# A change to a kernel

A Trainium2 kernel in raw Bass. Each change is traced through the code before it is run; then its result is given, and at the end why.

## The inputs

From the reference program:

~~~python
D_MODEL = 1024
BATCH = 1
SEQ = 512
DEPTH = 1
ATTN_HEAD_DIM = 64
ATTN_WIDTH = D_MODEL // 2
ATTN_HEADS = ATTN_WIDTH // ATTN_HEAD_DIM
GLA_HEADS = 4
GLA_VAL_WIDTH = D_MODEL // 2
GLA_KEY_WIDTH = GLA_VAL_WIDTH // 2
GLA_DK = GLA_KEY_WIDTH // GLA_HEADS
GLA_DV = GLA_VAL_WIDTH // GLA_HEADS
GLA_GATE_RANK = 16
GLA_TAU = 16.0
GLA_CHUNK = 64
MIX_WIDTH = ATTN_WIDTH + GLA_VAL_WIDTH
IN_SPLITS = (ATTN_WIDTH, ATTN_WIDTH, ATTN_WIDTH,
             GLA_KEY_WIDTH, GLA_KEY_WIDTH, GLA_VAL_WIDTH, GLA_VAL_WIDTH, 2 * GLA_GATE_RANK)
IN_WIDTH = sum(IN_SPLITS)
DILATED_BRANCHES = ((128, 1), (512, 4), (2048, 16))
HALF_SPAN = 64
T5_BUCKETS = 32
T5_MAX_DISTANCE = 1024
NEG_INF = -1e30
N_EXPERTS = 32
TOP_K = 4
D_FF = D_MODEL
SWIGLU_LIMIT = 7.0
SWIGLU_ALPHA = 1.702
MOE_BLOCK = 128
NORM_EPS = 1e-5
kernel_name = "hybrid_dilated_attn_gla_moe_encoder"
_drawn_inputs = setup_inputs
def setup_inputs(seed: int = 0) -> dict:
    key = jax.random.key(seed)
    ks = jax.random.split(key, 20)
    f32 = jnp.float32
    nrm = lambda k, shape, s: jax.random.normal(k, shape, f32) * s
    return {
        "x": nrm(ks[0], (BATCH, SEQ, D_MODEL), 1.0),
        "norm1_g": 1.0 + nrm(ks[1], (DEPTH, D_MODEL), 0.02),
        "w_in": nrm(ks[2], (DEPTH, D_MODEL, IN_WIDTH), D_MODEL ** -0.5),
        "rel_bias": nrm(ks[3], (T5_BUCKETS, ATTN_HEADS), 0.5),
        "gla_wg_fwd": nrm(ks[4], (DEPTH, GLA_GATE_RANK, GLA_KEY_WIDTH), GLA_GATE_RANK ** -0.5),
        "gla_bg_fwd": nrm(ks[5], (DEPTH, GLA_KEY_WIDTH), 0.1),
        "gla_wg_bwd": nrm(ks[6], (DEPTH, GLA_GATE_RANK, GLA_KEY_WIDTH), GLA_GATE_RANK ** -0.5),
        "gla_bg_bwd": nrm(ks[7], (DEPTH, GLA_KEY_WIDTH), 0.1),
        "gla_norm_g": 1.0 + nrm(ks[8], (DEPTH, GLA_VAL_WIDTH), 0.02),
        "w_out": nrm(ks[9], (DEPTH, MIX_WIDTH, D_MODEL), MIX_WIDTH ** -0.5),
        "norm2_g": 1.0 + nrm(ks[10], (DEPTH, D_MODEL), 0.02),
        "router_w": nrm(ks[11], (DEPTH, D_MODEL, N_EXPERTS), D_MODEL ** -0.5),
        "router_b": nrm(ks[12], (DEPTH, N_EXPERTS), 0.01),
        "moe_w1": nrm(ks[13], (DEPTH, N_EXPERTS, D_MODEL, 2 * D_FF), D_MODEL ** -0.5),
        "moe_b1": nrm(ks[14], (DEPTH, N_EXPERTS, 2 * D_FF), 0.01),
        "moe_w2": nrm(ks[15], (DEPTH, N_EXPERTS, D_FF, D_MODEL), D_FF ** -0.5),
        "moe_b2": nrm(ks[16], (DEPTH, N_EXPERTS, D_MODEL), 0.01),
        "final_g": 1.0 + nrm(ks[17], (D_MODEL,), 0.02),
    }
def setup_inputs(seed=0):
    import zlib
    import numpy as np
    out = dict(_drawn_inputs(seed))
    spreads = {}
    factors = {'moe_b1': 8.0, 'moe_b2': 8.0, 'final_g': 2.874}
    for name, (base, spread) in spreads.items():
        noise = np.random.default_rng([zlib.crc32(name.encode()), seed]).standard_normal(out[name].shape)
        drawn = base * np.exp(spread * noise) if base else spread * noise
        out[name] = __import__('jax').numpy.asarray(drawn.astype(out[name].dtype))
    for name, factor in factors.items():
        out[name] = (out[name] * factor).astype(out[name].dtype)
    return out
~~~

## The kernel

This version passes the check below. Parts that the changes do not touch are left out, as marked.

~~~python
from contextlib import ExitStack
import numpy as np
import concourse.bass as bass
from concourse import mybir
F32 = mybir.dt.float32
I32 = mybir.dt.int32
U32 = mybir.dt.uint32
ALU = mybir.AluOpType
ACT = mybir.ActivationFunctionType
AX = mybir.AxisListType
P = 128
D, SEQ = 1024, 512
NT, NK = SEQ // P, D // P
HA, DH = 8, 64
NP = HA // 2
HG, DK, DV = 4, 64, 128
CH = 64
NCH = SEQ // CH
RANK, TAU = 16, 16.0
IN_W = 3104
OFF_AQ, OFF_AK, OFF_AV, OFF_GQK, OFF_GV, OFF_GO, OFF_GZ = 0, 512, 1024, 1536, 2048, 2560, 3072
EPS = 1e-5
E, TOPK, FF = 32, 4, 1024
NF = FF // P
LIMIT, ALPHA = 7.0, 1.702
SLOTS = 96
MAXB = E + SEQ * TOPK // SLOTS
COLS = MAXB + 2
GR = 32
NG = SLOTS // GR
NJ = P // GR
THR = (SEQ - 1) // SLOTS
PAD = 4096
NEG = -1e30
REL = 1024
TW = SEQ + 3 * P
CI, CU, CO, CIO, CTH = 0, 128, 256, 384, 480
NCF = CTH + THR
CSEL = 0
CTK = CSEL + NG * P
CJ = CTK + NT * TOPK
NCL = CJ + 1
V1, V2, VB, VG, NV = 0, 8, 16, 20, 24
# ... lines 44 to 71 left out
def pre_jobs():
    jobs = [(("vec",), "v"), (("rel", 0), "v"), (("rel", 1), "a")]
    jobs += [(("nT", k), "va"[k % 2]) for k in range(NK)]
    jobs += [(("gqk", c), "a") for c in range(4)]
    jobs += [(("gz",), "v")] + [(("gate", i), "v") for i in range(4)]
    jobs += [(("gv", t), "a") for t in range(NT)] + [(("go", t), "a") for t in range(NT)]
    jobs += [(("aqk", c), "a") for c in range(8)] + [(("av", t), "a") for t in range(NT)]
    jobs += [(("kst", i), "a") for i in range(4)]
    jobs += [(("ds", i, par), "v") for i in range(4) for par in ((1, 0) if i < 2 else (0, 1))]
    for t in range(NT):
        jobs += [(("at", t, par), "v") for par in range(2)]
        if t:
            jobs += [(("o", t - 1, par), "a") for par in range(2)]
    jobs += [(("o", NT - 1, par), "a") for par in range(2)]
    for i in range(NP + 2):
        if i < NP:
            jobs += [(("s", 2 * i + hh, t), "v") for t in range(NT) for hh in range(2)]
        if i == 0:
            jobs += [(("gT", h), "a") for h in range(HG)]
        if i >= 2:
            jobs += [(("pv", i - 2), "a")]
        if 1 <= i <= NP:
            jobs += [(("pt", 2 * i - 2 + hh, kb), "va"[kb % 2]) for hh in range(2) for kb in range(NT)]
    for t in range(NT + 2):
        if t < NT:
            jobs += [(("wo", t, n), "v") for n in range(2)]
# ... lines 98 to 103 left out
def encoder_block(nc, x, norm1_g, norm2_g, bg_f, bg_b, gla_g, w_in, rel_bias, wg_f, wg_b, w_out, router_w, router_b,
                  w1, b1, w2, b2, final_g, const_f, const_late, const_i, const_rel, out):
    ctx = ExitStack()
    def sem(name):
        return ctx.enter_context(nc.semaphore(name))
    ARENA = 24832
    FIXED = 28376
    arena = ctx.enter_context(nc.sbuf_tensor("arena", [P, ARENA], F32))
    fixed = ctx.enter_context(nc.sbuf_tensor("fixed", [P, FIXED], F32))
    def view(buf, at, *shape, parts=P, dt=F32):
        n = int(np.prod(shape))
        a = buf[0:parts, at:at + n]
        if dt is not F32:
            a = a.bitcast(dt)
        if len(shape) == 2:
            a = a.rearrange("p (a b) -> p a b", a=shape[0])
        if len(shape) == 3:
            a = a.rearrange("p (a b c) -> p a b c", a=shape[0], b=shape[1])
        if len(shape) == 4:
            a = a.rearrange("p (a b c d) -> p a b c d", a=shape[0], b=shape[1], c=shape[2])
        return a
    R = [4096 * i for i in range(7)]
# ... lines 126 to 131 left out
    KD, KS = view(arena, R[2], 4, 512), view(arena, R[2] + 2048, 4, 512)
    ST = view(arena, R[0], 4, NCH, DV)
    KN = view(arena, R[1], 4, NT, P)
    AB = view(arena, R[3], 4, 512)
    OS = view(arena, R[3] + 2048, NT, 512)
    WO = view(arena, R[4], NK, D)
    W1 = view(arena, 0, NK, 2 * FF)
    W2 = view(arena, R[4], NF, D)
    at = 0
    def take(n):
        nonlocal at
        at += n
        return at - n
    o_x, o_nt, o_qk, o_av = take(4096), take(4096), take(4096), take(2048)
    o_gqk, o_gv, o_go, o_zt = take(2048), take(2048), take(2048), take(512)
    o_t, o_a = take(4 * TW), take(2048)
    X = view(fixed, o_x, NT, D)
    NTt = view(fixed, o_nt, NK, SEQ)
    MIX = view(fixed, o_nt, NK, SEQ)
    XN = view(fixed, o_qk, NT, D)
    QK = view(fixed, o_qk, NK, SEQ)
    AV = view(fixed, o_av, NT, 512)
    SG = view(fixed, o_av, NT, 512)
    GQ, GK = view(fixed, o_gqk, 2, SEQ), view(fixed, o_gqk + 1024, 2, SEQ)
    GV, GO = view(fixed, o_gv, NT, 512), view(fixed, o_go, NT, 512)
    ZT = view(fixed, o_zt, SEQ, parts=32)
    LP = [view(fixed, o, NT, SEQ) for o in (o_gqk, o_gv, o_go, o_a)]
    PT = [view(arena, R[3] + 2048 * i, NT, SEQ) for i in range(2)]
    RELF = view(fixed, o_go, REL, parts=HA)
    OH = view(fixed, o_gv, REL, parts=33)
    TB = view(fixed, o_t, 4, TW)
    AO = view(fixed, o_a, NT, 512)
    HN = view(fixed, o_qk, NT, D)
    HT = view(fixed, o_gqk, 2, NK, P)
    OHT = view(fixed, o_gqk + 3584, NT, TOPK, E)
    OHV = view(fixed, o_nt + 512, NT, TOPK, E)
    MSEL = view(fixed, o_gqk + 4096, NT, E)
    RK = view(fixed, o_nt + 1152, NT, E)
    LG = view(fixed, o_gqk + 4224, NT, E)
    MX = view(fixed, o_gqk + 4352, NT, 8)
    IX = view(fixed, o_gqk + 4384, NT, 8, dt=U32)
    IXF = view(fixed, o_gqk + 4416, NT, 8)
    GT = view(fixed, o_nt + 1504, NT, TOPK)
    RA, SA, OV, CA = (view(fixed, o_nt + 1520 + 16 * i, NT * TOPK) for i in range(4))
    OVC = view(fixed, o_nt + 1584, NT * TOPK, THR)
    CMP = view(fixed, o_nt + 1664, E, THR)
    NB = view(fixed, o_nt + 1824, E)
    BE = view(fixed, o_nt + 1856, E)
    BS = view(fixed, o_nt + 1888, E)
    EF = view(fixed, o_nt + 1920, MAXB, parts=1)
    g4 = view(fixed, o_nt + 1984, NT, 1)
    EC = view(fixed, o_nt + 2048, MAXB, E, parts=1)
    GM = view(fixed, o_nt + 3800, NT, E)
    ONS = view(fixed, o_gqk + 2048, NT * TOPK, SLOTS)
    ONC = view(fixed, o_av, 2, NT * TOPK, COLS)
    T96 = view(fixed, o_av + 1760, 2, COLS, parts=SLOTS)
    XG = view(fixed, o_qk, D, parts=SLOTS)
    XT = view(fixed, o_qk + 1024, NK, SLOTS)
    HB = view(fixed, o_nt, NG, 2 * FF // NJ)
    SGM = view(fixed, o_nt + 1536, NG, FF // NJ)
    ACTV = view(fixed, o_nt + 2304, NG, FF // NJ)
    ATT = view(fixed, o_gqk, NG, 2, NJ, GR)
    YN = view(fixed, o_gqk + 768, NG, D // NJ)
    o_l = o_t + 2304
    CL = view(fixed, o_l, NCL)
    SID = view(fixed, o_l + NCL, NG, COLS, dt=I32)
    GAT = view(fixed, o_l + NCL + NG * COLS, NG, COLS)
    TOK = view(fixed, o_l + NCL + 2 * NG * COLS, COLS, parts=SLOTS, dt=I32)
    B1T = view(fixed, o_t, 2 * FF // NJ)
    B1Q = view(fixed, o_t + 512, 2 * FF // NJ)
    FG = view(fixed, o_a, D)
    CF = view(fixed, take(NCF), NCF)
    CIt = view(fixed, take(2 * P), 2 * P, dt=I32)
    VT = view(fixed, take(NV), NV)
    GI = view(fixed, take(1), 1, parts=SLOTS, dt=I32)
    SI = view(fixed, take(NG), NG, dt=I32)
    GTC = view(fixed, take(NG), NG)
    GMT = view(fixed, o_a + 1024, SEQ, parts=E)
    B2R = view(fixed, o_t + 1024, D, parts=E)
    EG = view(fixed, take(32), 4, NCH)
    st4 = view(fixed, take(NT), NT)
    st16 = view(fixed, take(16), NT, HG)
    mx4 = view(fixed, take(16), 4, NT)
    den4 = view(fixed, take(16), 4, NT)
    rden = view(fixed, take(16), 4, NT)
    EMAP = view(fixed, take(64), 64, parts=1, dt=I32)
    RB = view(fixed, take(E), E)
# ... lines 219 to 221 left out
    VRW = view(fixed, o_zt, P, parts=NV)
    RX = view(fixed, o_zt + 128, HA, parts=33)
    WGt = view(fixed, o_t + 3 * FF, 2, 256, parts=32)
    JUNK = view(fixed, o_a, D)
    SCM = view(fixed, o_a, 512)
    ident = CF[:, CI:CI + P]
    ones = CF[:, CO:CO + P]
    above = CF[:, CU:CU + P]
    bank = [ctx.enter_context(nc.psum_tensor(f"bank{i}", [P, 512], F32)) for i in range(8)]
    rel_d = nc.dram_tensor("rel_d", [HA, REL], F32)
    hn_d = nc.dram_tensor("hn_d", [SEQ, D], F32)
    sum_d = nc.dram_tensor("sum_d", [SEQ * NJ, D // NJ], F32)
    jobs = pre_jobs()
# ... lines 235 to 242 left out
    def bank_of(name):
        return bank[index[name] % 8]
    def wait_empty(eng, *names):
        most = {}
        for n in names:
            j = index[n]
            most[jobs[j][1]] = max(most.get(jobs[j][1], 0), emptied[j])
        for e, v in most.items():
            eng.wait_ge(bank_empty[e], v)
    def wait_full(eng, name):
        eng.wait_ge(bank_full, index[name] + 1)
# ... lines 254 to 257 left out
    s_tb = [sem(f"toeplitz{i}_loaded") for i in range(4)]
    s_ms = sem("pool_memset")
    ch_v, ch_a = sem("vector_chain"), sem("scalar_chain")
    s_sq, s_sd, s_xn = sem("squares_summed"), sem("root_taken"), sem("x_normalized")
    s_var = sem("variance_ready")
# ... lines 263 to 266 left out
    s_os = sem("gla_out_ready")
    s_rd, s_pn = sem("denominators_inverted"), sem("probs_normalized")
    s_p, s_neg = sem("probs_ready"), sem("row_max_ready")
# ... lines 270 to 290 left out
    PE_PER_BLOCK = NK + NF // 2
    LATE = 3
    STEPS = 9
# ... lines 294 to 296 left out
    def _(sp):
# ... lines 298 to 306 left out
        wait_full(sp, ("av", NT - 1))
        sp.dma_start(WO, w_out.rearrange("(k p) n -> p k n", p=P)).then_inc(s_wo, 16)
        wait_empty(sp, *[("gT", h) for h in range(HG)])
        for k in range(NK):
            if k == 3 * NK // 4:
                wait_full(sp, ("pv", NP - 1))
            sp.dma_start(W1[:, k, :], w1[0, k * P:(k + 1) * P, :]).then_inc(s_w1[k], 16)
        wait_empty(sp, ("s", HA - 1, NT - 1))
        sp.wait_ge(s_b1z, 1)
        sp.dma_start(B1Q[::GR, :], b1[0, :].rearrange("(j n) -> j n", j=NJ)).then_inc(s_b1, 16)
# ... lines 317 to 323 left out
        with sp.Fori(1, blocks) as g:
            e = sp.value_load(EMAP[0:1, bass.ds(g, 1)], min_val=0, max_val=E - 1)
            sp.wait_ge(s_b1p, g)
            sp.dma_start(B1Q[::GR, :], b1[bass.ds(e, 1), :].rearrange("e (j n) -> (e j) n", j=NJ)).then_inc(s_b1, 16)
            for k in range(NK):
                sp.wait_ge(s_used, PE_PER_BLOCK * g - PE_PER_BLOCK + k + 1)
# ... lines 330 to 349 left out
    def _(pe):
        done = [0]
        def begin(name):
            j = index[name]
            assert j == done[0], (name, jobs[done[0]])
            done[0] += 1
            if j >= 8:
                pe.wait_ge(bank_empty[jobs[j - 8][1]], emptied[j - 8])
            return bank[j % 8]
        def full(ins):
            ins.then_inc(bank_full, 1)
# ... lines 361 to 377 left out
        def features(name, w, c):
            b = begin(name)
            for k in range(NK):
                m = pe.matmul(b[:, :], w[:, k, c * P:(c + 1) * P], NTt[:, k, :], start=k == 0, stop=k == NK - 1)
            full(m)
        def tokens(name, w, t):
            b = begin(name)
            for k in range(NK):
                m = pe.matmul(b[:, :], NTt[:, k, t * P:(t + 1) * P], w[:, k, :], start=k == 0, stop=k == NK - 1)
            full(m)
# ... lines 388 to 408 left out
        pe.wait_ge(s_win["av"], 16)
        for t in range(NT):
            tokens(("av", t), win["av"], t)
        for i in range(4):
            pe.wait_ge(s_k, i + 1)
            b = begin(("kst", i))
            for t in range(NT):
# ... lines 416 to 429 left out
        def scores(t):
            for par in range(2):
                b = begin(("at", t, par))
                r = slice(DK * par, DK * par + DK)
                for fc in range(2):
                    for d in range(2):
                        i = 2 * d + fc
                        n = 2 * fc + d
                        m = pe.matmul(b[:, n * P:(n + 1) * P], KD[r, i, t * P:(t + 1) * P],
                                      QD[r, i, t * P:(t + 1) * P], start=True, stop=True)
                full(m)
        def gla_out(t):
            wait_empty(pe, ("at", t, 1))
            if t == 0:
                wait_empty(pe, ("ds", 3, 1))
            for par in range(2):
                b = begin(("o", t, par))
                r = slice(DK * par, DK * par + DK)
                for fc in range(2):
                    col = slice(fc * DV, (fc + 1) * DV)
                    h = 2 * fc + par
                    for d in range(2):
                        slot = 2 * fc + d
                        m = pe.matmul(b[:, col], AB[:, 2 * (t % 2) + par, slot * P:(slot + 1) * P],
                                      GV[:, t, h * DV:(h + 1) * DV], start=d == 0, stop=False, skip_group_check=True)
                    parts = [(d, half) for d in range(2) for half in range(2)
                             if (d, 2 * t + half) not in ((0, 0), (1, NCH - 1))]
                    for q, (d, half) in enumerate(parts):
                        i, n = 2 * d + fc, 2 * t + half
                        m = pe.matmul(b[CH * half:CH * half + CH, col], QD[r, i, n * CH:(n + 1) * CH],
                                      ST[r, i, n, :], start=False, stop=q == len(parts) - 1, skip_group_check=True)
                full(m)
        for t in range(NT):
            scores(t)
            if t:
                gla_out(t - 1)
        gla_out(NT - 1)
        for i in range(NP + 2):
            if i < NP:
                for t in range(NT):
                    for hh in range(2):
                        r = slice(DH * hh, DH * hh + DH)
                        b = begin(("s", 2 * i + hh, t))
                        full(pe.matmul(b[:, :], QK[r, i, t * P:(t + 1) * P], QK[r, NP + i, :],
                                       start=True, stop=True))
            if i == 0:
                for h in range(HG):
                    b = begin(("gT", h))
                    for t in range(NT):
                        if h == 0:
                            pe.wait_ge(s_os, t + 1)
                        m = pe.transpose(b[:, t * P:(t + 1) * P], OS[:, t, h * DV:(h + 1) * DV], ident)
                    full(m)
            if i >= 2:
                j = i - 2
                wait_empty(pe, *[("pt", 2 * j + hh, kb) for hh in range(2) for kb in range(NT)])
                b = begin(("pv", j))
                for kb in range(NT):
                    for hh in range(2):
                        h = 2 * j + hh
                        m = pe.matmul(b[DH * hh:DH * hh + DH, :], AV[:, kb, h * DH:(h + 1) * DH], PT[hh][:, kb, :],
                                      start=kb == 0, stop=kb == NT - 1)
                full(m)
            if 1 <= i <= NP:
                for hh in range(2):
                    h = 2 * i - 2 + hh
                    pe.wait_ge(s_pn, NT * h + NT)
                    for kb in range(NT):
                        b = begin(("pt", h, kb))
                        for t in range(NT):
                            m = pe.transpose(b[:, t * P:(t + 1) * P], LP[h % 4][:, t, kb * P:(kb + 1) * P], ident)
                        full(m)
        wait_empty(pe, ("pv", NP - 1), *[("gT", h) for h in range(HG)])
        pe.wait_ge(s_wo, 16)
        for t in range(NT + 2):
# ... lines 505 to 557 left out
        def x_transposes(n):
            pe.wait_ge(s_gath, n)
            for q in range(2):
                for c in range(4):
                    k = 4 * q + c
                    m = pe.transpose(bank[6 + q][:, c * SLOTS:(c + 1) * SLOTS], XG[:, k * P:(k + 1) * P],
                                     ident[0:SLOTS, 0:SLOTS])
                m.then_inc(s_xtp, 1)
        def hidden(r, k):
            for j in range(NJ):
                m = pe.matmul(bank[r][GR * j:GR * (j + 1), :], XT[:, k, GR * r:GR * (r + 1)],
                              W1[:, k, 512 * j:512 * (j + 1)], start=k == 0, stop=k == NK - 1)
            return m
        def product(r, f2):
            for c in range(2):
                for j in range(NJ):
                    m = pe.matmul(bank[3 + r // 2][GR * j:GR * (j + 1), 256 * (r % 2):256 * (r % 2 + 1)],
                                  ATT[:, r, c, f2, :], W2[:, 2 * f2 + c, 256 * j:256 * (j + 1)],
                                  start=f2 == 0 and c == 0 and r != 1, stop=f2 == NF // 2 - 1 and c == 1,
                                  skip_group_check=True)
            return m
# ... lines 579 to 597 left out
            def act_transposes(r):
                pe.wait_ge(s_act, NG * g + r + 1)
                for c in range(2):
                    m = pe.transpose(bank[r][:, c * P:(c + 1) * P], ACTV[:, r, c * P:(c + 1) * P], ident)
                m.then_inc(s_atp, 1)
# ... lines 603 to 625 left out
        for t in range(NT):
            for n in range(2):
                pe.matmul(bank[2 * t + n][:, :], GMT[:, t * P:(t + 1) * P], B2R[:, n * 512:(n + 1) * 512],
                          start=True, stop=True).then_inc(s_gb, 1)
    @block.gpsimd
    def _(pool):
# ... lines 632 to 638 left out
        pool.wait_ge(s_sq, NT)
        pool.memset(AO[:, 0:2, :], 1.0).then_inc(s_ms, 1)
        pool.wait_ge(s_ms, 3)
        pool.memset(AO[:, 0, bass.ds(0, NCH, CH)], 0.0).then_inc(s_ms, 1)
        pool.memset(AO[:, 1, bass.ds(CH - 1, NCH, CH)], 0.0).then_inc(s_ms, 1)
        wait_full(pool, ("aqk", 3))
        pool.memset(AB, 0.0).then_inc(s_zero, 1)
        for h in range(HA):
            pool.wait_ge(s_rd, h // 2 + 1)
            for t in range(NT):
                pool.tensor_scalar(LP[h % 4][:, t, :], LP[h % 4][:, t, :], rden[:, h % 4, t:t + 1], None,
                                   ALU.mult).then_inc(s_pn, 1)
        def hold(n):
            pool.tensor_tensor(held[:, 2 + n:3 + n], held[:, 0:1], held[:, 1:2], ALU.add)
        wait_empty(pool, ("s", HA - 1, NT - 1))
        pool.memset(B1Q, 0.0).then_inc(s_b1z, 1)
        last_token, last_row = (pool.to_reg(n - 1) for n in (SEQ, SEQ * NJ))
# ... lines 656 to 659 left out
        def gather(column, copied):
            pool.tensor_copy(GI, TOK[:, column]).then_inc(s_idx, 1)
            pool.wait_ge(s_idx, copied)
            hold(NG)
            pool.indirect_dma_start(out=XG, out_offset=None, in_=hn_d.ap(),
                                    in_offset=bass.IndirectOffsetOnAxis(GI, 0),
                                    bounds_check=last_token, oob_is_err=False).then_inc(s_gath, 16)
# ... lines 667 to 672 left out
        with pool.Fori(0, blocks) as g:
            pool.wait_ge(s_gath, 16 * g + 32)
            pool.wait_ge(s_xtp, 2 * g + 4)
            gather(bass.ds(g + 2, 1), 2 * g + 4)
            pool.tensor_copy(SI, SID[:, :, bass.ds(g, 1)].rearrange("p a b -> p (a b)")).then_inc(s_idx, 1)
            pool.wait_ge(s_idx, 2 * g + 5)
            for r in range(NG):
# ... lines 680 to 686 left out
    def _(act):
        chain = [0]
        def link(ins):
            chain[0] += 1
            ins.then_inc(ch_a, 1)
            act.wait_ge(ch_a, chain[0])
        def emptied_by(ins):
            ins.then_inc(bank_empty["a"], 1)
        def plain(name, dst, scale=1.0):
            wait_full(act, name)
            emptied_by(act.activation(dst, bank_of(name)[:, :], ACT.Copy, scale=scale))
# ... lines 698 to 723 left out
        for h in range(4):
            act.dma_start(TB[:, h, :], bass.AP(rel_d, h * REL, [[1, P], [1, TW]])).then_inc(s_tb[h], 16)
        for t in range(NT):
            plain(("gv", t), GV[:, t, :])
# ... lines 728 to 730 left out
        for t in range(NT):
            act.activation(SG[:, t, :], GO[:, t, :], ACT.Exp, scale=-1.0).then_inc(s_sge, 1)
        for i in range(4):
            act.wait_ge(s_b, i + 1)
            act.wait_ge(s_gd, i + 1)
            first = 0 if i >= 2 else CH - 1
            act.activation(EG[:, i, :], gB[:, i, bass.ds(first, NCH, CH)], ACT.Exp, scale=1.0 / TAU).then_inc(s_ex, 1)
            act.activation(QD[:, i, :], gB[:, i, :], ACT.Exp, scale=1.0 / TAU).then_inc(s_ex, 1)
            act.activation(KD[:, i, :], gB[:, i, :], ACT.Exp, scale=-1.0 / TAU).then_inc(s_ex, 1)
            act.activation(KS[:, i, :], KS[:, i, :], ACT.Exp, scale=1.0 / TAU).then_inc(s_ex, 1)
        for c in range(8):
            plain(("aqk", c), QK[:, c, :], 0.125 if c < 4 else 1.0)
# ... lines 743 to 745 left out
        for i in range(4):
            wait_full(act, ("kst", i))
            emptied_by(act.activation(KN[:, i, :, :], bank_of(("kst", i))[:, :].rearrange("p (a b) -> p a b", b=P), ACT.Copy))
        for t in range(NT):
            for par in range(2):
                wait_full(act, ("o", t, par))
                emptied_by(act.activation(OS[:, t, :].rearrange("p (f q e) -> p q f e", f=2, q=2)[:, par, :, :],
                                          bank_of(("o", t, par))[:, 0:256].rearrange("p (f e) -> p f e", f=2), ACT.Copy))
        act.wait_ge(s_var, 2)
        act.activation(st16, st16, ACT.Sqrt).then_inc(s_sd, 1)
        def probs(h):
            act.wait_ge(s_neg, h // 2 + 1)
            for t in range(NT):
                act.activation(LP[h % 4][:, t, :], LP[h % 4][:, t, :], ACT.Exp, bias=mx4[:, h % 4, t:t + 1],
                               accum_out=den4[:, h % 4, t:t + 1]).then_inc(s_p, 1)
            if h < 4:
                act.dma_start(TB[:, h, :], bass.AP(rel_d, (h + 4) * REL, [[1, P], [1, TW]])
                              ).then_inc(s_tb[h], 16)
        for i in range(NP + 2):
            if i == 0:
                for h in range(HG):
                    plain(("gT", h), MIX[:, 4 + h, :], VT[:, VG + h:VG + h + 1])
            for hh in range(2):
                if i < NP:
                    probs(2 * i + hh)
                if i >= 2 and hh == 0:
                    plain(("pv", i - 2), MIX[:, i - 2, :])
                if 1 <= i <= NP:
                    for kb in (1, 3):
                        plain(("pt", 2 * i - 2 + hh, kb), PT[hh][:, kb, :])
        wait_full(act, ("s", HA - 1, NT - 1))
        act.wait_ge(s_neg, NP)
        act.dma_start(RWs, router_w.rearrange("(k p) e -> p k e", p=P)).then_inc(s_rw, 16)
        act.dma_start(CL, const_late).then_inc(s_rw, 16)
        act.dma_start(RB, bass.AP(router_b.tensor, 0, [[0, P], [1, E]])).then_inc(s_rw, 16)
        def transposed(t):
            wait_full(act, ("hT", t, 1))
            emptied_by(act.activation(HT[:, t % 2, 4:8, :],
                                      bank_of(("hT", t, 1))[:, :].rearrange("p (a b) -> p a b", b=P), ACT.Copy))
        wait_full(act, ("pt", HA - 1, NT - 1))
        for t in range(NT):
            wait_empty(act, ("wo", t, 1))
            act.activation(JUNK, X[:, t, :], ACT.Square, accum_out=st4[:, t:t + 1]).then_inc(s_sq, 1)
            act.wait_ge(s_var, 3 + t)
            act.activation(st4[:, t:t + 1], st4[:, t:t + 1], ACT.Sqrt).then_inc(s_sd, 1)
            if t:
                transposed(t - 1)
# ... lines 793 to 796 left out
        act.wait_ge(s_exg, 1)
        act.activation(GT, GT, ACT.Exp).then_inc(s_exr, 1)
        wait_full(act, ("gmT",))
        emptied_by(act.activation(GMT, bank_of(("gmT",))[0:E, :], ACT.Copy))
        act.dma_start(FG, bass.AP(final_g.tensor, 0, [[0, P], [1, D]])).then_inc(s_fg, 16)
        act.wait_ge(s_emap, 1)
        blocks = act.value_load(EMAP[0:1, MAXB:MAXB + 1], min_val=E, max_val=MAXB)
        with act.Fori(0, blocks) as g:
            def sigmoid(r):
                act.wait_ge(s_gi, NG * g + r + 1)
                act.activation(SGM[:, r, :], HB[:, r, 0:512:2], ACT.Sigmoid, scale=ALPHA).then_inc(s_sig, 1)
            def transposed_act(r):
                act.wait_ge(s_atp, NG * g + r + 1)
                act.activation(ATT[:, r, :, :, :].rearrange("p c j t -> p (c j t)"),
                               bank[r][:, 0:256], ACT.Copy).then_inc(s_at, 1)
# ... lines 812 to 833 left out
    def _(v):
        chain = [0]
        def link(ins):
            chain[0] += 1
            ins.then_inc(ch_v, 1)
            v.wait_ge(ch_v, chain[0])
        def emptied_by(ins):
            ins.then_inc(bank_empty["v"], 1)
        def chunks(a):
            return a.rearrange("p (n c) -> p n c", c=CH)
        def bcast(a, n):
            return a.unsqueeze(len(a.shape)).to_broadcast([*a.shape, n])
        def inv_root(stat, n, nth, k):
            v.tensor_scalar(stat, stat, 1.0 / k, EPS, ALU.mult, ALU.add).then_inc(s_var, 1)
            v.wait_ge(s_sd, nth)
            link(v.reciprocal(stat, stat))
# ... lines 850 to 870 left out
        for i in range(4):
# ... lines 872 to 874 left out
            v.tensor_tensor_scan(gB[:, i, rev], AO[:, i // 2, rev], gA[:, i, rev], 0.0,
                                 ALU.mult, ALU.add).then_inc(s_b, 1)
            v.wait_ge(s_b, i + 1)
            first = 0 if i >= 2 else CH - 1
            v.tensor_tensor(chunks(KS[:, i, :]), bcast(gB[:, i, bass.ds(first, NCH, CH)], CH), chunks(gB[:, i, :]),
                            ALU.subtract).then_inc(s_gd, 1)
        for t in range(NT):
            v.wait_ge(s_sge, t + 1)
            link(v.tensor_scalar(SG[:, t, :], SG[:, t, :], 1.0, None, ALU.add))
            link(v.reciprocal(SG[:, t, :], SG[:, t, :]))
            v.tensor_tensor(GO[:, t, :], GO[:, t, :], SG[:, t, :], ALU.mult).then_inc(s_sgd, 1)
        wait_empty(v, ("gqk", 3))
        for i in range(4):
            v.wait_ge(s_ex, 4 * i + 4)
            v.tensor_tensor(KS[:, i, :], KS[:, i, :], GK[:, i % 2, :], ALU.mult).then_inc(s_k, 1)
            v.tensor_tensor(KD[:, i, :], KD[:, i, :], GK[:, i % 2, :], ALU.mult).then_inc(ch_v, 1)
            v.tensor_tensor(QD[:, i, :], QD[:, i, :], GQ[:, i % 2, :], ALU.mult).then_inc(ch_v, 1)
            chain[0] += 2
        v.wait_ge(ch_v, chain[0])
        for i in range(4):
            back = i >= 2
            wait_full(v, ("ds", i, 1 if back else 0))
            v.wait_ge(s_ex, 4 * i + 4)
# ... lines 898 to 908 left out
                else:
                    emptied_by(ins)
                    wait_empty(v, ("ds", i, n % 2))
        mask = CIt[:, 0:2 * P].rearrange("p (d c) -> p d c", d=2)
        v.wait_ge(s_zero, 1)
        for t in range(NT):
            for par in range(2):
# ... lines 916 to 922 left out
                    if fc == 0:
                        link(ins)
                emptied_by(ins)
        for t in range(NT):
            wait_empty(v, ("o", t, 1))
            link(v.tensor_tensor(AO[:, 2, :], OS[:, t, :], OS[:, t, :], ALU.mult))
            link(v.tensor_reduce(st16[:, t, :], AO[:, 2, :].rearrange("p (h e) -> p h e", h=HG), AX.X, ALU.add))
        inv_root(st16, 16, 2, DV)
        for t in range(NT):
            o3 = OS[:, t, :].rearrange("p (h e) -> p h e", h=HG)
            link(v.tensor_tensor(o3, o3, bcast(st16[:, t, :], DV), ALU.mult))
            v.tensor_tensor(OS[:, t, :], OS[:, t, :], GO[:, t, :], ALU.mult).then_inc(s_os, 1)
        for i in range(NP + 1):
            if i < NP:
                pair = slice(2 * (i % 2), 2 * (i % 2) + 2)
                for t in range(NT):
                    for h in (2 * i, 2 * i + 1):
                        if t == 0:
                            v.wait_ge(s_tb[h % 4], 16 * (h // 4 + 1))
                            if i >= 2:
                                wait_full(v, ("pt", h - 4, NT - 1))
                        wait_full(v, ("s", h, t))
                        emptied_by(v.tensor_tensor_reduce(
                            out=LP[h % 4][:, t, :], in0=bank_of(("s", h, t))[:, :],
                            in1=TB[:, h % 4, t * P:t * P + SEQ][:, ::-1], scale=1.0, scalar=-3.0e38,
                            op0=ALU.add, op1=ALU.max, accum_out=mx4[:, h % 4, t:t + 1]))
                wait_empty(v, ("s", 2 * i + 1, NT - 1))
                v.tensor_scalar(mx4[:, pair, :], mx4[:, pair, :], -1.0, None, ALU.mult).then_inc(s_neg, 1)
            if i >= 1:
                for hh in range(2):
                    h = 2 * i - 2 + hh
                    for kb in (0, 2):
                        wait_full(v, ("pt", h, kb))
                        if kb == 0 and hh == 0 and i >= 2:
                            wait_full(v, ("pv", i - 2))
                        emptied_by(v.tensor_copy(PT[hh][:, kb, :], bank_of(("pt", h, kb))[:, :]))
            if i < NP:
                v.wait_ge(s_p, 2 * NT * (i + 1))
                v.reciprocal(rden[:, pair, :], den4[:, pair, :]).then_inc(s_rd, 1)
        v.wait_ge(s_rw, 48)
        for k in range(NK):
            ins = v.tensor_scalar(RWs[:, k, :], RWs[:, k, :], VT[:, V2 + k:V2 + k + 1], None, ALU.mult)
        ins.then_inc(s_rw2, 1)
        io = CF[:, CIO:CIO + E]
        def top4(t):
            wait_full(v, ("lg", t))
            emptied_by(v.tensor_tensor(LG[:, t, :], bank_of(("lg", t))[:, 0:E], RB, ALU.add))
            wait_empty(v, ("lg", t))
            link(v.max(MX[:, t, :], LG[:, t, :]))
            link(v.max_index(IX[:, t, :], MX[:, t, :], LG[:, t, :]))
            link(v.tensor_copy(IXF[:, t, :], IX[:, t, :]))
            link(v.tensor_tensor(OHT[:, t, :, :], bcast(IXF[:, t, 0:TOPK], E),
                                 io.unsqueeze(1).to_broadcast([P, TOPK, E]), ALU.is_equal))
            v.tensor_reduce(MSEL[:, t, :], OHT[:, t, :, :].rearrange("p k e -> p e k"), AX.X, ALU.add).then_inc(s_dt, 1)
        for t in range(NT + 2):
            if t < NT:
# ... lines 979 to 984 left out
                inv_root(st4[:, t:t + 1], 1, 3 + t, D)
                v.tensor_scalar(HN[:, t, :], X[:, t, :], st4[:, t:t + 1], None, ALU.mult).then_inc(s_xn, 1)
            if t >= 2:
                top4(t - 2)
# ... lines 989 to 1005 left out
        def chosen(dst, by_expert):
            link(v.tensor_tensor(OHV, OHT, by_expert, ALU.mult))
            link(v.tensor_reduce(dst.rearrange("p (t k) -> p t k", t=NT), OHV, AX.X, ALU.add))
# ... lines 1009 to 1044 left out
        def gain(q):
            return bcast(VT[:, V2 + 4 * q:V2 + 4 * q + 4], SLOTS)
        def four(b):
            return b[:, 0:4 * SLOTS].rearrange("p (a b) -> p a b", a=4)
        def next_tokens(base, n):
            v.wait_ge(s_b1, n)
            for q in range(2):
                v.wait_ge(s_xtp, base + q + 1)
                v.tensor_tensor(XT[:, 4 * q:4 * q + 4, :], four(bank[6 + q]), gain(q), ALU.mult).then_inc(s_xt, 1)
            v.stream_shuffle(B1T, B1Q, [0] * GR).then_inc(s_b1p, 1)
# ... lines 1055 to 1057 left out
        before = chain[0]
        with v.Fori(0, blocks) as g:
            steps = [0]
            def step(ins):
                steps[0] += 1
                ins.then_inc(ch_v, 1)
                v.wait_ge(ch_v, STEPS * g + before + steps[0])
            v.wait_ge(s_xt, 2 * g + 2)
            v.wait_ge(s_b1p, g + 1)
            def clamp(r):
                if r < NG - 1:
                    v.wait_ge(s_hf, 2 * g + r + 1)
                else:
                    v.wait_ge(s_used, PE_PER_BLOCK * g + NK)
                z = HB[:, r, :]
                glu, lin = z[:, 0:512:2], z[:, 1:512:2]
                step(v.tensor_tensor(z, bank[r][:, :], B1T, ALU.add))
                v.tensor_scalar(glu, glu, LIMIT, None, ALU.min).then_inc(s_gi, 1)
                step(v.tensor_scalar(lin, lin, LIMIT, -LIMIT, ALU.min, ALU.max))
                v.wait_ge(s_gi, NG * g + r + 1)
                step(v.scalar_tensor_tensor(lin, lin, 1.0, glu, ALU.add, ALU.mult))
            def swiglu(r):
                v.wait_ge(s_sig, NG * g + r + 1)
                v.tensor_tensor(ACTV[:, r, :], HB[:, r, 1:512:2], SGM[:, r, :], ALU.mult).then_inc(s_act, 1)
# ... lines 1082 to 1089 left out
        def final_step(ins):
            sums[0] += 1
            ins.then_inc(s_sum, 1)
            v.wait_ge(s_sum, sums[0])
        def add_rows(t):
            v.wait_ge(s_yl[t], 16)
            for n in range(2):
                half = X[:, t, 512 * n:512 * (n + 1)]
                v.wait_ge(s_gb, 2 * t + n + 1)
                ins = v.tensor_tensor(half, bank[2 * t + n][:, :], half, ALU.add)
            ins.then_inc(s_acc, 1)
        def final_norm(t):
            v.wait_ge(s_sq, 2 * NT + t + 1)
            st = st4[:, t:t + 1]
            v.tensor_scalar(st, st, 1.0 / D, EPS, ALU.mult, ALU.add).then_inc(s_var, 1)
            v.wait_ge(s_sd, 7 + t)
            final_step(v.reciprocal(st, st))
            v.scalar_tensor_tensor(X[:, t, :], X[:, t, :], st, FG, ALU.mult, ALU.mult).then_inc(s_fin, 1)
# ... lines 1108 to 1114 left out
def kernel(**inputs):
# ... lines 1116 to 1130 left out
    args = [nc.dram_tensor(f"in_{n}", v.shape, mybir.dt.from_np(v.dtype), kind="ExternalInput").ap()
            for n, v in arrays.items()]
    args.append(nc.dram_tensor("out_y", (SEQ, D), F32, kind="ExternalOutput").ap())
# ... lines 1134 to 1137 left out
~~~

## The check

Each version is built for the chip and then run in the instruction-level simulator with its race detector on. The run must end, and the outputs must be finite and agree with the reference within bounds. A version can fail by a data race, a semaphore race, a deadlock, NaN or inf, wrong values, a read of memory that it has not written, or a refusal by the build. The simulator fills memory that was never written with NaN and refuses most reads of bytes that still belong to an earlier tile.

## Change 1, to the kernel above

~~~diff
--- before.py
+++ after.py
@@ -76,6 +76,7 @@
     jobs += [(("gz",), "v")] + [(("gate", i), "v") for i in range(4)]
     jobs += [(("gv", t), "a") for t in range(NT)] + [(("go", t), "a") for t in range(NT)]
     jobs += [(("aqk", c), "a") for c in range(8)] + [(("av", t), "a") for t in range(NT)]
+    jobs += [(("s", hh, t), "v") for t in range(NT) for hh in range(2)]
     jobs += [(("kst", i), "a") for i in range(4)]
     jobs += [(("ds", i, par), "v") for i in range(4) for par in ((1, 0) if i < 2 else (0, 1))]
     for t in range(NT):
@@ -83,15 +84,15 @@
         if t:
             jobs += [(("o", t - 1, par), "a") for par in range(2)]
     jobs += [(("o", NT - 1, par), "a") for par in range(2)]
-    for i in range(NP + 2):
+    for i in range(1, NP + 2):
         if i < NP:
             jobs += [(("s", 2 * i + hh, t), "v") for t in range(NT) for hh in range(2)]
-        if i == 0:
-            jobs += [(("gT", h), "a") for h in range(HG)]
         if i >= 2:
             jobs += [(("pv", i - 2), "a")]
-        if 1 <= i <= NP:
-            jobs += [(("pt", 2 * i - 2 + hh, kb), "va"[kb % 2]) for hh in range(2) for kb in range(NT)]
+        if i == 2:
+            jobs += [(("gT", h), "a") for h in range(HG)]
+        if i <= NP:
+            jobs += [(("pt", 2 * i - 2 + hh, kb), "vaaa"[kb]) for hh in range(2) for kb in range(NT)]
     for t in range(NT + 2):
         if t < NT:
             jobs += [(("wo", t, n), "v") for n in range(2)]
@@ -155,8 +156,8 @@
     GQ, GK = view(fixed, o_gqk, 2, SEQ), view(fixed, o_gqk + 1024, 2, SEQ)
     GV, GO = view(fixed, o_gv, NT, 512), view(fixed, o_go, NT, 512)
     ZT = view(fixed, o_zt, SEQ, parts=32)
-    LP = [view(fixed, o, NT, SEQ) for o in (o_gqk, o_gv, o_go, o_a)]
-    PT = [view(arena, R[3] + 2048 * i, NT, SEQ) for i in range(2)]
+    LP = [view(fixed, o, NT, SEQ) for o in (o_gqk, o_nt, o_gv, o_go, o_gqk, o_a, o_gv, o_go)]
+    PT = [view(arena, R[1] + 2048 * i, NT, SEQ) for i in range(2)]
     RELF = view(fixed, o_go, REL, parts=HA)
     OH = view(fixed, o_gv, REL, parts=33)
     TB = view(fixed, o_t, 4, TW)
@@ -307,8 +308,8 @@
         wait_full(sp, ("av", NT - 1))
         sp.dma_start(WO, w_out.rearrange("(k p) n -> p k n", p=P)).then_inc(s_wo, 16)
         wait_empty(sp, *[("gT", h) for h in range(HG)])
-        for k in range(NK):
-            if k == 3 * NK // 4:
+        for k in (0, 1, 4, 5, 6, 7, 2, 3):
+            if k == 2:
                 wait_full(sp, ("pv", NP - 1))
             sp.dma_start(W1[:, k, :], w1[0, k * P:(k + 1) * P, :]).then_inc(s_w1[k], 16)
         wait_empty(sp, ("s", HA - 1, NT - 1))
@@ -409,6 +410,14 @@
         pe.wait_ge(s_win["av"], 16)
         for t in range(NT):
             tokens(("av", t), win["av"], t)
+        def attention_scores(i):
+            for t in range(NT):
+                for hh in range(2):
+                    r = slice(DH * hh, DH * hh + DH)
+                    b = begin(("s", 2 * i + hh, t))
+                    full(pe.matmul(b[:, :], QK[r, i, t * P:(t + 1) * P], QK[r, NP + i, :], start=True, stop=True))
+        wait_empty(pe, ("aqk", 0), ("aqk", NP))
+        attention_scores(0)
         for i in range(4):
             pe.wait_ge(s_k, i + 1)
             b = begin(("kst", i))
@@ -464,22 +473,9 @@
             if t:
                 gla_out(t - 1)
         gla_out(NT - 1)
-        for i in range(NP + 2):
+        for i in range(1, NP + 2):
             if i < NP:
-                for t in range(NT):
-                    for hh in range(2):
-                        r = slice(DH * hh, DH * hh + DH)
-                        b = begin(("s", 2 * i + hh, t))
-                        full(pe.matmul(b[:, :], QK[r, i, t * P:(t + 1) * P], QK[r, NP + i, :],
-                                       start=True, stop=True))
-            if i == 0:
-                for h in range(HG):
-                    b = begin(("gT", h))
-                    for t in range(NT):
-                        if h == 0:
-                            pe.wait_ge(s_os, t + 1)
-                        m = pe.transpose(b[:, t * P:(t + 1) * P], OS[:, t, h * DV:(h + 1) * DV], ident)
-                    full(m)
+                attention_scores(i)
             if i >= 2:
                 j = i - 2
                 wait_empty(pe, *[("pt", 2 * j + hh, kb) for hh in range(2) for kb in range(NT)])
@@ -490,14 +486,22 @@
                         m = pe.matmul(b[DH * hh:DH * hh + DH, :], AV[:, kb, h * DH:(h + 1) * DH], PT[hh][:, kb, :],
                                       start=kb == 0, stop=kb == NT - 1)
                 full(m)
-            if 1 <= i <= NP:
+            if i == 2:
+                for h in range(HG):
+                    b = begin(("gT", h))
+                    for t in range(NT):
+                        if h == 0:
+                            pe.wait_ge(s_os, t + 1)
+                        m = pe.transpose(b[:, t * P:(t + 1) * P], OS[:, t, h * DV:(h + 1) * DV], ident)
+                    full(m)
+            if i <= NP:
                 for hh in range(2):
                     h = 2 * i - 2 + hh
                     pe.wait_ge(s_pn, NT * h + NT)
                     for kb in range(NT):
                         b = begin(("pt", h, kb))
                         for t in range(NT):
-                            m = pe.transpose(b[:, t * P:(t + 1) * P], LP[h % 4][:, t, kb * P:(kb + 1) * P], ident)
+                            m = pe.transpose(b[:, t * P:(t + 1) * P], LP[h][:, t, kb * P:(kb + 1) * P], ident)
                         full(m)
         wait_empty(pe, ("pv", NP - 1), *[("gT", h) for h in range(HG)])
         pe.wait_ge(s_wo, 16)
@@ -643,11 +647,6 @@
         pool.memset(AO[:, 1, bass.ds(CH - 1, NCH, CH)], 0.0).then_inc(s_ms, 1)
         wait_full(pool, ("aqk", 3))
         pool.memset(AB, 0.0).then_inc(s_zero, 1)
-        for h in range(HA):
-            pool.wait_ge(s_rd, h // 2 + 1)
-            for t in range(NT):
-                pool.tensor_scalar(LP[h % 4][:, t, :], LP[h % 4][:, t, :], rden[:, h % 4, t:t + 1], None,
-                                   ALU.mult).then_inc(s_pn, 1)
         def hold(n):
             pool.tensor_tensor(held[:, 2 + n:3 + n], held[:, 0:1], held[:, 1:2], ALU.add)
         wait_empty(pool, ("s", HA - 1, NT - 1))
@@ -746,32 +745,34 @@
         for i in range(4):
             wait_full(act, ("kst", i))
             emptied_by(act.activation(KN[:, i, :, :], bank_of(("kst", i))[:, :].rearrange("p (a b) -> p a b", b=P), ACT.Copy))
+        def probs(h):
+            act.wait_ge(s_neg, h // 2 + 1)
+            for t in range(NT):
+                act.activation(LP[h][:, t, :], LP[h][:, t, :], ACT.Exp, bias=mx4[:, h % 4, t:t + 1],
+                               accum_out=den4[:, h % 4, t:t + 1]).then_inc(s_p, 1)
+            if h < 4:
+                act.dma_start(TB[:, h, :], bass.AP(rel_d, (h + 4) * REL, [[1, P], [1, TW]])
+                              ).then_inc(s_tb[h], 16)
+        probs(0)
+        probs(1)
         for t in range(NT):
             for par in range(2):
                 wait_full(act, ("o", t, par))
                 emptied_by(act.activation(OS[:, t, :].rearrange("p (f q e) -> p q f e", f=2, q=2)[:, par, :, :],
                                           bank_of(("o", t, par))[:, 0:256].rearrange("p (f e) -> p f e", f=2), ACT.Copy))
-        act.wait_ge(s_var, 2)
-        act.activation(st16, st16, ACT.Sqrt).then_inc(s_sd, 1)
-        def probs(h):
-            act.wait_ge(s_neg, h // 2 + 1)
-            for t in range(NT):
-                act.activation(LP[h % 4][:, t, :], LP[h % 4][:, t, :], ACT.Exp, bias=mx4[:, h % 4, t:t + 1],
-                               accum_out=den4[:, h % 4, t:t + 1]).then_inc(s_p, 1)
-            if h < 4:
-                act.dma_start(TB[:, h, :], bass.AP(rel_d, (h + 4) * REL, [[1, P], [1, TW]])
-                              ).then_inc(s_tb[h], 16)
-        for i in range(NP + 2):
-            if i == 0:
-                for h in range(HG):
-                    plain(("gT", h), MIX[:, 4 + h, :], VT[:, VG + h:VG + h + 1])
+        for i in range(1, NP + 2):
             for hh in range(2):
                 if i < NP:
                     probs(2 * i + hh)
                 if i >= 2 and hh == 0:
                     plain(("pv", i - 2), MIX[:, i - 2, :])
-                if 1 <= i <= NP:
-                    for kb in (1, 3):
+                if i == 2 and hh == 0:
+                    act.wait_ge(s_var, 2)
+                    act.activation(st16, st16, ACT.Sqrt).then_inc(s_sd, 1)
+                    for h in range(HG):
+                        plain(("gT", h), MIX[:, 4 + h, :], VT[:, VG + h:VG + h + 1])
+                if i <= NP:
+                    for kb in range(1, NT):
                         plain(("pt", 2 * i - 2 + hh, kb), PT[hh][:, kb, :])
         wait_full(act, ("s", HA - 1, NT - 1))
         act.wait_ge(s_neg, NP)
@@ -891,6 +892,41 @@
             v.tensor_tensor(QD[:, i, :], QD[:, i, :], GQ[:, i % 2, :], ALU.mult).then_inc(ch_v, 1)
             chain[0] += 2
         v.wait_ge(ch_v, chain[0])
+        def logits(i):
+            pair = slice(2 * (i % 2), 2 * (i % 2) + 2)
+            for t in range(NT):
+                for h in (2 * i, 2 * i + 1):
+                    if t == 0:
+                        v.wait_ge(s_tb[h % 4], 16 * (h // 4 + 1))
+                        if i >= 2:
+                            wait_full(v, ("pt", h - 4, NT - 1))
+                    wait_full(v, ("s", h, t))
+                    emptied_by(v.tensor_tensor_reduce(
+                        out=LP[h][:, t, :], in0=bank_of(("s", h, t))[:, :],
+                        in1=TB[:, h % 4, t * P:t * P + SEQ][:, ::-1], scale=1.0, scalar=-3.0e38,
+                        op0=ALU.add, op1=ALU.max, accum_out=mx4[:, h % 4, t:t + 1]))
+            wait_empty(v, ("s", 2 * i + 1, NT - 1))
+            v.tensor_scalar(mx4[:, pair, :], mx4[:, pair, :], -1.0, None, ALU.mult).then_inc(s_neg, 1)
+        def normalize(i):
+            pair = slice(2 * (i % 2), 2 * (i % 2) + 2)
+            v.wait_ge(s_p, 2 * NT * (i + 1))
+            v.reciprocal(rden[:, pair, :], den4[:, pair, :]).then_inc(s_rd, 1)
+            v.wait_ge(s_rd, i + 1)
+            for h in (2 * i, 2 * i + 1):
+                for t in range(NT):
+                    v.tensor_scalar(LP[h][:, t, :], LP[h][:, t, :], rden[:, h % 4, t:t + 1], None,
+                                    ALU.mult).then_inc(s_pn, 1)
+        def gla_norm():
+            for t in range(NT):
+                wait_empty(v, ("o", t, 1))
+                link(v.tensor_tensor(AO[:, 2, :], OS[:, t, :], OS[:, t, :], ALU.mult))
+                link(v.tensor_reduce(st16[:, t, :], AO[:, 2, :].rearrange("p (h e) -> p h e", h=HG), AX.X, ALU.add))
+            inv_root(st16, 16, 2, DV)
+            for t in range(NT):
+                o3 = OS[:, t, :].rearrange("p (h e) -> p h e", h=HG)
+                link(v.tensor_tensor(o3, o3, bcast(st16[:, t, :], DV), ALU.mult))
+                v.tensor_tensor(OS[:, t, :], OS[:, t, :], GO[:, t, :], ALU.mult).then_inc(s_os, 1)
+        logits(0)
         for i in range(4):
             back = i >= 2
             wait_full(v, ("ds", i, 1 if back else 0))
@@ -909,6 +945,7 @@
                 else:
                     emptied_by(ins)
                     wait_empty(v, ("ds", i, n % 2))
+        normalize(0)
         mask = CIt[:, 0:2 * P].rearrange("p (d c) -> p d c", d=2)
         v.wait_ge(s_zero, 1)
         for t in range(NT):
@@ -923,42 +960,19 @@
                     if fc == 0:
                         link(ins)
                 emptied_by(ins)
-        for t in range(NT):
-            wait_empty(v, ("o", t, 1))
-            link(v.tensor_tensor(AO[:, 2, :], OS[:, t, :], OS[:, t, :], ALU.mult))
-            link(v.tensor_reduce(st16[:, t, :], AO[:, 2, :].rearrange("p (h e) -> p h e", h=HG), AX.X, ALU.add))
-        inv_root(st16, 16, 2, DV)
-        for t in range(NT):
-            o3 = OS[:, t, :].rearrange("p (h e) -> p h e", h=HG)
-            link(v.tensor_tensor(o3, o3, bcast(st16[:, t, :], DV), ALU.mult))
-            v.tensor_tensor(OS[:, t, :], OS[:, t, :], GO[:, t, :], ALU.mult).then_inc(s_os, 1)
-        for i in range(NP + 1):
+        for i in range(1, NP + 1):
             if i < NP:
-                pair = slice(2 * (i % 2), 2 * (i % 2) + 2)
-                for t in range(NT):
-                    for h in (2 * i, 2 * i + 1):
-                        if t == 0:
-                            v.wait_ge(s_tb[h % 4], 16 * (h // 4 + 1))
-                            if i >= 2:
-                                wait_full(v, ("pt", h - 4, NT - 1))
-                        wait_full(v, ("s", h, t))
-                        emptied_by(v.tensor_tensor_reduce(
-                            out=LP[h % 4][:, t, :], in0=bank_of(("s", h, t))[:, :],
-                            in1=TB[:, h % 4, t * P:t * P + SEQ][:, ::-1], scale=1.0, scalar=-3.0e38,
-                            op0=ALU.add, op1=ALU.max, accum_out=mx4[:, h % 4, t:t + 1]))
-                wait_empty(v, ("s", 2 * i + 1, NT - 1))
-                v.tensor_scalar(mx4[:, pair, :], mx4[:, pair, :], -1.0, None, ALU.mult).then_inc(s_neg, 1)
-            if i >= 1:
-                for hh in range(2):
-                    h = 2 * i - 2 + hh
-                    for kb in (0, 2):
-                        wait_full(v, ("pt", h, kb))
-                        if kb == 0 and hh == 0 and i >= 2:
-                            wait_full(v, ("pv", i - 2))
-                        emptied_by(v.tensor_copy(PT[hh][:, kb, :], bank_of(("pt", h, kb))[:, :]))
+                logits(i)
+            if i == 2:
+                gla_norm()
+            for hh in range(2):
+                h = 2 * i - 2 + hh
+                wait_full(v, ("pt", h, 0))
+                if hh == 0 and i >= 2:
+                    wait_full(v, ("pv", i - 2))
+                emptied_by(v.tensor_copy(PT[hh][:, 0, :], bank_of(("pt", h, 0))[:, :]))
             if i < NP:
-                v.wait_ge(s_p, 2 * NT * (i + 1))
-                v.reciprocal(rden[:, pair, :], den4[:, pair, :]).then_inc(s_rd, 1)
+                normalize(i)
         v.wait_ge(s_rw, 48)
         for k in range(NK):
             ins = v.tensor_scalar(RWs[:, k, :], RWs[:, k, :], VT[:, V2 + k:V2 + k + 1], None, ALU.mult)
~~~

### Trace

**Step 1. Hunks in order.**
- `pre_jobs`: eight `("s", hh, t)` jobs move ahead of `kst`. The `i` loop starts at 1, `gT` moves to `i == 2` after `pv 0`, and `pt` owners become `"vaaa"`.
- `LP` becomes eight views and `PT` moves to `R[1]`.
- SP: the W1 load order becomes 0, 1, 4–7, 2, 3, with the `pv` wait before k = 2.
- PE: `attention_scores(0)` runs after the `av` tokens, `gT` runs at `i == 2`, and `pt` reads `LP[h]`.
- Pool: the probability scaling is removed.
- ACT: `probs(0)` and `probs(1)` run before the `o` copies. The `Sqrt` of `st16` and the `gT` copies move to `i == 2, hh == 0`.
- DVE: `logits`, `normalize` and `gla_norm` are defined. The order is `logits(0)`, states, `normalize(0)`, masks, then the loop with `gla_norm()` at `i == 2`.

**Step 2. Job order against PE.** PE runs the `av` tokens, `attention_scores(0)`, `kst`, `ds`, `at`/`o`, then for i = 1: s(2,3), pt(0,1). For i = 2 it runs s(4,5), pv 0, gT, pt(2,3). For i = 5 it runs only pv 3. The list gives the same sequence, so `assert j == done[0]` holds on the printed part. A `pt` bank has kb 0 emptied by DVE and kb 1–3 by ACT. DVE copies only kb 0 and ACT does `range(1, NT)`, so the owners agree.

**Step 3. Addresses.** Summing the `take` calls gives o_nt = 4096, o_qk = 8192, o_av = 12288, o_gqk = 14336, o_gv = 16384, o_go = 18432, o_zt = 20480, o_t = 20992. With TW = 896, o_a = 24576. Each LP view is 2048 words.
- LP[0], LP[4]: GQ and GK.
- LP[1]: NTt k 0–3, which is also MIX 0–3.
- LP[2], LP[6]: GV.
- LP[3], LP[7]: 18432–20480, exactly GO.
- LP[5]: 24576–26624, exactly AO.

**Step 4. Are the first overlays dead when written?** `logits(0)` writes LP[0] after `v.wait_ge(ch_v, chain[0])`, behind the last GQ/GK product. LP[1] covers NTt, whose last PE readers are the `av` tokens. `wait_full(v, ("s", h, t))` comes from a later matmul, and the Trainium skill's TensorE page says matmuls complete in program order. MIX[:, 0, :] is written after pv 0, which PE runs after pt(1). LP[2] is written after s(2,0), behind `gla_out(3)`, the last GV reader. These close.

**Step 5. Is the pipeline free of a cycle?** DVE `logits(0)` needs s(0,·), which needs `aqk` and `av` emptied by ACT. ACT does that before `kst`. `kst` on PE needs the recycled s banks, freed by `logits(0)`. ACT then runs `probs(0)` and `probs(1)` on s_neg 1, giving s_p 8 for `normalize(0)`. At i = 1, `logits(1)` gives s_neg 2, ACT runs probs(2), pt(0, 1–3), probs(3), and `normalize(1)` sees s_p 16. At i = 2, `logits(2)` gives s_neg 3. ACT runs probs(4) and the pv 0 copy, then waits `act.wait_ge(s_var, 2)`. DVE's `gla_norm` raises s_var to 2 and waits s_sd 2, which that Sqrt supplies. s_os then releases PE's gT. No cycle appears.

**Step 6. PT and W1.** PT covers arena 4096–8192. KN, its first half, is last read by `ds`, before pt(0). Whether another buffer occupies the second half lies in the omitted lines 126–131. W1 k = 2, 3 occupy the same words and wait for pv 3, the last PT reader. OS, at R[3] + 2048, now lives until gT, and W1 k = 7 waits for all four gT. Nothing printed is at odds.

**Step 7. Removed Pool scaling.** `normalize(i)` waits s_rd `i + 1`, then increments s_pn eight times, in head order. PE's `NT * h + NT` wants 4 for h = 0, 20 for h = 4, 32 for h = 7; totals reach 8, 16, 24, 32. rden is read on the engine that wrote it, behind a wait. Pool's B1Q memset still waits for s(7,3). This closes.

**Step 8. Does GO survive until `gla_norm`?** `gla_norm` executes `v.tensor_tensor(OS[:, t, :], OS[:, t, :], GO[:, t, :], ALU.mult)` at i = 2. At i = 1 DVE ran `logits(1)`, whose h = 3 trips wrote LP[3][:, 0..3, :], all 2048 words of GO. probs(3) and `normalize(1)` then turned them into probabilities. Thus gate rows are replaced by head 3's attention probabilities on every schedule. These accesses are ordered: `normalize(1)` waited s_p 16, DVE's wait in `logits(2)` for s(5,3) to be emptied covers `normalize(1)` before `gla_norm`, and PE's pt(3) only reads. The result here is wrong but finite.

**Step 9. Does `gla_norm`'s scratch survive beside LP[5]?** In the same trip `logits(2)` has filled LP[5], rows t = 0..3, at 24576. `gla_norm` then does `link(v.tensor_tensor(AO[:, 2, :], OS[:, t, :], OS[:, t, :], ALU.mult))`, words 25600–26112. Those are LP[5][:, 2, :]. The last trip, t = 3, leaves OS[:, 3, :]² there.

**Step 10. Is that a race with ACT's probs(5)?** ACT's i = 2 order is probs(4), pv 0, wait s_var 2, Sqrt, gT, pt(2), then probs(5). The scratch writes and reduces are each waited on through `link`, before `inv_root` increments s_var to 2. probs(5) therefore follows them. No race; ACT simply reads the squares as logits.

**Step 11. What does the Exp of those squares give?** `act.activation(LP[h]..., ACT.Exp, bias=mx4[...])` computes exp(os² − rowmax), where rowmax is that of the overwritten logits, a few units. OS is still unnormalised here for t = 3 in that scratch. Projections from a normalised x and weights of spread D^-0.5 have unit size. The log gate divided by 16 decays about 0.05 per token, so some 10 tokens per direction count in squares. Even with a 1/8 scale on q, |os| has spread near 4. fp32 exp overflows near 88.7, so |os| above about 10 is enough, and there are 128 × 512 values. Some give inf. The exact q scale is in omitted lines; without it the values are larger still.

**Step 12. Propagation.** `accum_out` makes den4 inf for such rows, `rden` becomes 0, and `normalize(2)` multiplies inf by 0, giving NaN in LP[5]. PE transposes it through a matmul with the identity, and pv 2 multiplies it into MIX, hence the output.

**Step 13. Weighing.** Two overwrites are certain on every schedule: GO by LP[3], and LP[5] row 2 by the squares. Both are ordered, so neither is a race. GO alone would give wrong finite values. The second should overflow the exponential and produce inf, then NaN, which is met ahead of a comparison of values. The forecast is NaN or inf, with wrong values as the alternative if the squares stay below the overflow.

Verdict before the run: it produces NaN or inf (chance of passing: 3 in 100).

### Result

The version produced NaN or inf.

~~~text
NonfiniteError: dt.float32@fixed_set+25600:[[28376, 128], [1, 512]]_acted has 3168 nonfinite elements, 4.833984375%
~~~

## Trying a fix

Steps 9 to 11 found it: `fixed_set+25600` with 512 columns is LP[5] row t = 2, after ACT's Exp; 3168 of 65536 elements is the printed 4.83 percent. Step 8's overwrite of GO by LP[3] would show next, so both overlays need separate storage.

~~~diff
--- before.py
+++ after.py
@@ -157,5 +157,6 @@
     GV, GO = view(fixed, o_gv, NT, 512), view(fixed, o_go, NT, 512)
     ZT = view(fixed, o_zt, SEQ, parts=32)
-    LP = [view(fixed, o, NT, SEQ) for o in (o_gqk, o_nt, o_gv, o_go, o_gqk, o_a, o_gv, o_go)]
+    LP = [view(fixed, o, NT, SEQ) for o in (o_gqk, o_nt, o_gv)] + [KD]
+    LP += [view(fixed, o, NT, SEQ) for o in (o_gqk, o_a, o_gv, o_go)]
     PT = [view(arena, R[1] + 2048 * i, NT, SEQ) for i in range(2)]
     RELF = view(fixed, o_go, REL, parts=HA)
@@ -309,5 +310,7 @@
         sp.dma_start(WO, w_out.rearrange("(k p) n -> p k n", p=P)).then_inc(s_wo, 16)
         wait_empty(sp, *[("gT", h) for h in range(HG)])
-        for k in (0, 1, 4, 5, 6, 7, 2, 3):
+        for k in (0, 1, 5, 6, 7, 4, 2, 3):
+            if k == 4:
+                wait_full(sp, ("pt", 3, NT - 1))
             if k == 2:
                 wait_full(sp, ("pv", NP - 1))
@@ -920,6 +923,6 @@
             for t in range(NT):
                 wait_empty(v, ("o", t, 1))
-                link(v.tensor_tensor(AO[:, 2, :], OS[:, t, :], OS[:, t, :], ALU.mult))
-                link(v.tensor_reduce(st16[:, t, :], AO[:, 2, :].rearrange("p (h e) -> p h e", h=HG), AX.X, ALU.add))
+                link(v.tensor_tensor(AB[:, 2, :], OS[:, t, :], OS[:, t, :], ALU.mult))
+                link(v.tensor_reduce(st16[:, t, :], AB[:, 2, :].rearrange("p (h e) -> p h e", h=HG), AX.X, ALU.add))
             inv_root(st16, 16, 2, DV)
             for t in range(NT):
~~~

KD and AB have no reader after `gla_out(3)`, which precedes s(2,0) on PE. GO thus survives until `gla_norm`, and LP[5] keeps its logits. W1 k = 4 now waits for pt(3), the last reader of LP[3]; W1 k = 6 already waits for gT, behind the squares. No space is added. The remaining risk is a left-out overlay, or a later fault that the NaN hid; a pass is likely. Chance of passing: 83 in 100.

The patched version passed the check.

The pass confirms that both clobbered buffers now survive, and it met no race or deadlock from KD and AB in their second use; the patched version was not run on a chip. The patch cures the fault. It adds one wait: W1 k = 4 is loaded after k = 5 to 7 and waits for pt(3). For k = 2 and 3 the wait adds nothing, since they already waited for pv 3, which PE runs after pt(3). The LP and scratch hunks were tested only together, so neither is proven alone.

## Why change 1 failed

The code gives the rule: a reused buffer must be dead when its next owner writes it, and semaphores that order the two writes do not keep the first one's data. In the passing kernel DVE ran the whole gating and its squares before the first logits, so that order and DVE's waits kept GO and the scratch apart from every LP.

A chip would be harmed (not run): the semaphores give it the same order, so it exponentiates squares. Whether its table returns inf or a saturated value does not matter to that.

The trace in hindsight. The forecast was right, and steps 9 to 11 decided it.

Step 11's size of OS was an estimate resting on left-out scaling lines; the first run settles that enough elements overflow. Step 12's path to the output was not seen, because the message stops at the activation.

Step 8's second fault is real in the code, though no message shows it. The patched version lacks it, because only LP[7] now lies at `o_go`, written by `logits(3)` after `gla_norm`. Step 6's doubt about PT's second half rested on left-out lines; the patched version keeps PT there and passes.

To carry over. When a block moves later past writers of overlaid buffers, add up the addresses of everything it reads and of its scratch. Compare what it reads with each overlay written before its new place, and its scratch with each overlay whose data is still to be read there.
